# A change to a kernel

A Trainium2 kernel in raw Bass. Each change is traced through the code before it is run; then its result is given, and at the end why.

## The inputs

From the reference program:

~~~python
D_MODEL = 1024
BATCH = 1
SEQ = 128
DEPTH = 2
DEC_BATCH = 1
DEC_SEQ = 512
PAST_LEN = 128
GRID_W = 64
N_MIXERS = 2
N_ATTN_LAYERS = (DEPTH + N_MIXERS - 1) // N_MIXERS
N_POOL_LAYERS = DEPTH // N_MIXERS
N_HEADS = 8
N_KV_HEADS = 2
HEAD_DIM = 128
GROUP = N_HEADS // N_KV_HEADS
QKV_DIM = (N_HEADS + 2 * N_KV_HEADS) * HEAD_DIM
ROPE_AXIS_DIM = HEAD_DIM // 2
ROPE_THETA = 10000.0
Q_BLOCK = 128
POOL_WINDOWS = (2, 4, 8, 16)
N_POOL_GROUPS = 4
POOL_GROUP_DIM = D_MODEL // N_POOL_GROUPS
PEER_HEADS = 8
PEER_N_KEYS = 128
PEER_N_EXPERTS = PEER_N_KEYS * PEER_N_KEYS
PEER_TOPK = 16
PEER_QUERY_DIM = 256
PEER_HALF = PEER_QUERY_DIM // 2
PEER_BLOCK = 128
EPS = 1e-6
kernel_name = "hybrid_dit_gqa_pool_peer_step"
_drawn_inputs = setup_inputs
def setup_inputs(seed: int = 0) -> dict:
    key = jax.random.key(seed)
    ks = jax.random.split(key, 24)
    f32 = jnp.float32
    nrm = lambda k, shp: jax.random.normal(k, shp, f32)
    return {
        "x_prompt": nrm(ks[0], (BATCH, SEQ, D_MODEL)),
        "x_sample": nrm(ks[1], (DEC_BATCH, DEC_SEQ, D_MODEL)),
        "cache_k": nrm(ks[2], (DEC_BATCH, N_ATTN_LAYERS, PAST_LEN, N_KV_HEADS, HEAD_DIM)),
        "cache_v": nrm(ks[3], (DEC_BATCH, N_ATTN_LAYERS, PAST_LEN, N_KV_HEADS, HEAD_DIM)),
        "c": nrm(ks[4], (DEC_BATCH, D_MODEL)),
        "c_ctx": nrm(ks[5], (D_MODEL,)),
        "ada_w": nrm(ks[6], (DEPTH, D_MODEL, 6 * D_MODEL)) * (0.5 * D_MODEL ** -0.5),
        "ada_b": nrm(ks[7], (DEPTH, 6 * D_MODEL)) * 0.02,
        "norm_mix_g": 1.0 + 0.1 * nrm(ks[8], (DEPTH, D_MODEL)),
        "norm_ffn_g": 1.0 + 0.1 * nrm(ks[9], (DEPTH, D_MODEL)),
        "final_norm_g": 1.0 + 0.1 * nrm(ks[10], (D_MODEL,)),
        "attn_w_qkv": nrm(ks[11], (N_ATTN_LAYERS, D_MODEL, QKV_DIM)) * D_MODEL ** -0.5,
        "attn_q_norm_g": 1.0 + 0.1 * nrm(ks[12], (N_ATTN_LAYERS, HEAD_DIM)),
        "attn_k_norm_g": 1.0 + 0.1 * nrm(ks[13], (N_ATTN_LAYERS, HEAD_DIM)),
        "attn_w_o": nrm(ks[14], (N_ATTN_LAYERS, N_HEADS * HEAD_DIM, D_MODEL)) * (N_HEADS * HEAD_DIM) ** -0.5,
        "pool_w": nrm(ks[15], (N_POOL_LAYERS, N_POOL_GROUPS, POOL_GROUP_DIM, POOL_GROUP_DIM)) * POOL_GROUP_DIM ** -0.5,
        "pool_scale": 1.0 + 0.1 * nrm(ks[16], (N_POOL_LAYERS, D_MODEL)),
        "peer_wq": nrm(ks[17], (DEPTH, D_MODEL, PEER_HEADS * PEER_QUERY_DIM)) * D_MODEL ** -0.5,
        "peer_keys": nrm(ks[18], (DEPTH, PEER_HEADS, 2, PEER_N_KEYS, PEER_HALF)) * PEER_HALF ** -0.5,
        "peer_u": nrm(ks[19], (DEPTH, PEER_N_EXPERTS, D_MODEL)) * D_MODEL ** -0.5,
        "peer_v": nrm(ks[20], (DEPTH, PEER_N_EXPERTS, D_MODEL)),
    }
def setup_inputs(seed=0):
    import zlib
    import numpy as np
    out = dict(_drawn_inputs(seed))
    spreads = {}
    factors = {'attn_q_norm_g': 2.679}
    for name, (base, spread) in spreads.items():
        noise = np.random.default_rng([zlib.crc32(name.encode()), seed]).standard_normal(out[name].shape)
        drawn = base * np.exp(spread * noise) if base else spread * noise
        out[name] = __import__('jax').numpy.asarray(drawn.astype(out[name].dtype))
    for name, factor in factors.items():
        out[name] = (out[name] * factor).astype(out[name].dtype)
    return out
~~~

## The kernel

This version passes the check below. Parts that the changes do not touch are left out, as marked.

~~~python
from contextlib import ExitStack
import numpy as np
import concourse.bass as bass
from concourse import mybir
ALU = mybir.AluOpType
ACT = mybir.ActivationFunctionType
AX = mybir.AxisListType
F32 = mybir.dt.float32
U32 = mybir.dt.uint32
P = 128
D = 1024
K = D // P
DEPTH = 2
TS, TP = 512, 128
T = TS + TP
TILES = T // P
SEGS = ((0, TS), (TS, T))
NH, NKV, HD = 8, 2, 128
KT = (P + TS) // P
SCALE = HD ** -0.5
EPS = 1e-6
WINDOWS = (2, 4, 8, 16)
PH, NKEY, TOPK = 8, 128, 16
HP = 2 * PH
NE = NKEY * NKEY
CH = 512
NADA = 6 * D // CH
NMIX = 2 * D // CH
PAD = 8
PW = PAD + TS + 2 * PAD + TP + PAD
PSEG = ((PAD, PAD + TS), (3 * PAD + TS, 3 * PAD + T))
LOWEST = -3.0e38
RING = 4
ROWS = 8
ITERS = P // ROWS
GROUP = 4
GROUPS = NKEY // GROUP
ST = TS // P
TB = 64
HOT = 4
SLOTS = 4
TILE_ORDER = (TILES - 1,) + tuple(range(ST))
F32R = mybir.dt.float32r
O_C = 0
O_B = O_C + 2 * K
O_G = O_B + DEPTH * 6 * K
O_H = O_G + 5 * K
O_PS = O_H + 2
N_SMALL = O_PS + K
C_ID, C_ONE, C_ROT, C_IO = 0, P, 2 * P, 3 * P
N_CONST = 4 * P
ADA_FIRST = [(0, j) for j in range(NMIX)]
ADA_LATER = [(0, j) for j in range(NMIX, NADA)] + [(1, j) for j in range(NADA)]
def order_of_units():
    def ada(some, i):
        return ([(("ada",) + some[i], "A")] if i < len(some) else []) + ([(("adat",) + some[i - 1], "A")] if i else [])
    o = []
    for i in range(NMIX + 1):
        o += ada(ADA_FIRST, i)
    o += [(("norm", 0), "A")]
    for s in range(NH + NKV + 2):
        if s < NH + NKV:
            o.append((("proj", s), "A"))
        if 1 <= s < NH + NKV + 1:
            o.append((("hsum", s - 1), "A"))
        if s >= 2:
            o.append((("rot", s - 2), "D"))
    o += [(("v", t), "A") for t in range(TILES)]
    n_att = NH * TILES
    for n in range(n_att + 3):
        if n < n_att:
            o.append((("score", n), "A"))
        if n // 2 < len(ADA_LATER):
            o.append((("adat" if n % 2 else "ada",) + ADA_LATER[n // 2], "A"))
        if 2 <= n < n_att + 2:
            o.append((("pt", n - 2), "D"))
        if n >= 3 and (n - 3) % TILES == TILES - 1:
            o.append((("pv", (n - 3) // TILES), "A"))
    o += [(("wo", m), "D") for m in range(K)]
    for L in range(DEPTH):
        if L:
            o += [(("norm", 2), "A")]
            o += [(("pool", m), "D") for m in range(K)]
        o += [(("norm", 2 * L + 1), "A")]
        o += [(("wq", L, c), "A") for c in range(HP)]
        o += [(("htok", L), "A"), (("ob", L), "D")]
    o += [(("norm", 4), "A")]
    return o
def build(nc, ins, outs):
    xT_d, small_d, const_d, trig_d, inv_d, ck_d, cv_d, ada_d, qkv_d, wo_d, pw_d, wq_d, keys_d, u_d, v_d, uT_d = ins
    y_d, nk_d, nv_d = outs
    ORDER = order_of_units()
    A, Dn = {}, {}
    for name, cls in ORDER:
        table = A if cls == "A" else Dn
        table[name] = len(table)
    chunks = [(("ada",) + a, ("ada",) + a) for a in ADA_FIRST]
    chunks += [(("qkv", 0), ("proj", 3)), (("qkv", 1), ("proj", 7)), (("qkv", 2), ("v", TILES - 1))]
    chunks += [(("ada",) + a, ("ada",) + a) for a in ADA_LATER]
    chunks += [(("wo", 0), ("wo", 3)), (("wo", 1), ("wo", 7))]
    chunks += [(("wq", 0, i), ("wq", 0, 4 * i + 3)) for i in range(4)]
    chunks += [(("pool",), ("pool", K - 1))]
    chunks += [(("wq", 1, i), ("wq", 1, 4 * i + 3)) for i in range(4)]
    CN = {c[0]: n for n, c in enumerate(chunks)}
    with ExitStack() as ctx:
        def sb(name, shape, dt=F32, where=None):
            return (where or ctx).enter_context(nc.sbuf_tensor(name, shape, dt))
        def sem(name):
            return ctx.enter_context(nc.semaphore(name))
        bankA = [ctx.enter_context(nc.psum_tensor(f"bankA{i}", [P, 1024], F32)) for i in range(2)]
        bankD = [ctx.enter_context(nc.psum_tensor(f"bankD{i}", [P, 1024], F32)) for i in range(2)]
        gates_d = nc.dram_tensor("gates_scratch", [TS // TB, P, NKEY, TB], F32).ap()
        xT = sb("xT", [P, K, T])
        hT = sb("hT", [P, K, T])
        small = sb("small", [P, N_SMALL])
        const = sb("const", [P, N_CONST])
        epsb = sb("epsb", [P, 1])
        cs = sb("cs", [P, K, 2])
        mod = sb("mod", [P, DEPTH, 6, K, 2])
        amod = sb("amod", [P, DEPTH, 2, K, 2])
        idx = sb("idx", [P, P], U32)
        gate = sb("gate", [P, P])
        aval = sb("aval", [P, P])
        actg = sb("actg", [P, P])
        a8 = sb("a8", [P, ROWS])
        idxc = sb("idxc", [P, 2, RING], U32)
        ident = const[:, C_ID:C_ID + P]
        ones = const[:, C_ONE:C_ONE + P]
        rotp = const[:, C_ROT:C_ROT + P]
        iota = const[:, C_IO:C_IO + P]
        with ExitStack() as front:
            std = sb("std", [P, T], where=front)
            keys = sb("keys", [P, HP, NKEY], where=front)
            adar = sb("adar", [2, 2, CH], where=front)
            with ExitStack() as att:
                trig = sb("trig", [P, 2, TS], where=att)
                kA = sb("kA", [P, NKV, KT * P], where=att)
                kP = sb("kP", [P, NKV, P], where=att)
                vA = sb("vA", [P, KT, NKV * HD], where=att)
                vP = sb("vP", [P, NKV * HD], where=att)
                PTp = sb("PTp", [P, 2, P], where=att)
                prob = sb("prob", [P, 2, KT * P], where=att)
                qraw = sb("qraw", [P, 2, T], where=att)
                hsq = sb("hsq", [P, 2, T], where=att)
                hstd = sb("hstd", [P, 2, T], where=att)
                qn = sb("qn", [P, 2, TS], where=att)
                ropes = sb("ropes", [P, 2, TS], where=att)
                smx = sb("smx", [P, 2, 4], where=att)
                with ExitStack() as wide:
                    qT = sb("qT", [P, HP, T], where=wide)
                    wch = sb("wch", [P, 2, K * CH], where=wide)
                    sq = sb("sq", [P, K, T], where=wide)
                with ExitStack() as gb:
                    pickT = sb("pickT", [P, 3, P], where=gb)
                    hot = sb("hot", [P, SLOTS, 2, HOT, P], where=gb)
                    gbuf = sb("gbuf", [P, 2, NKEY, TB], where=gb)
            QT, OT = qT[:, 0:NH, :], qT[:, NH:2 * NH, :]
            PT = sq[:, :, :].rearrange("p k t -> p (k t)").rearrange("p (b j q) -> p b j q", b=2, j=KT)
            with ExitStack() as rt:
                sc = sb("sc", [P, 2, TILES, NKEY], where=rt)
                sc2 = sb("sc2", [P, 2, TILES, NKEY], where=rt)
                cand = sb("cand", [P, TILES, TOPK * TOPK], where=rt)
                cand2 = sb("cand2", [P, TILES, TOPK * TOPK], where=rt)
                mask = sb("mask", [P, 2, TILES, TOPK, TOPK], where=rt)
                top = sb("top", [P, 2, TILES, TOPK], where=rt)
                topi = sb("topi", [P, 2, TILES, TOPK], U32, where=rt)
                topf = sb("topf", [P, 2, TILES, TOPK], where=rt)
                csv = sb("csv", [P, TILES, TOPK], where=rt)
                csi = sb("csi", [P, TILES, TOPK], U32, where=rt)
                pick = sb("pick", [P, 2, TILES * TOPK], U32, where=rt)
                pickf = sb("pickf", [P, 2, TILES * TOPK], where=rt)
                i12 = sb("i12", [P, TILES, 2, PH * TOPK], where=rt)
                gt = sb("gt", [P, TILES, PH * TOPK], where=rt)
                gsum = sb("gsum", [P, TILES * PH], where=rt)
            with ExitStack() as pl:
                inv = sb("inv", [P, 4, T], where=pl)
                pad = sb("pad", [P, 3, 2, PW], where=pl)
        with ExitStack() as dn:
            hh = sb("hh", [P, K, TS], F32R, where=dn)
            hl = sb("hl", [P, K, TS], F32R, where=dn)
            uraw = sb("uraw", [P, 2, D], where=dn)
            uh = sb("uh", [P, 2, D], F32R, where=dn)
            ul = sb("ul", [P, 2, D], F32R, where=dn)
            vraw = sb("vraw", [P, 2, D], where=dn)
            vh = sb("vh", [P, GROUP, D], F32R, where=dn)
            vl = sb("vl", [P, GROUP, D], F32R, where=dn)
            wt = sb("wt", [P, 2, TS], where=dn)
            wh = sb("wh", [P, GROUP, TS], F32R, where=dn)
            wl = sb("wl", [P, GROUP, TS], F32R, where=dn)
            gp = sb("gp", [P, 2, TS // TB, 2, TB], where=dn)
            rows = sb("rows", [P, RING, D], where=dn)
            htok = sb("htok", [P, D], where=dn)
            acc = sb("acc", [P, 2, D], where=dn)
        abank = [bankA[i][:, 0:TS] for i in range(2)]
        obank = [bankD[i // 2][:, 512 * (i % 2):512 * (i % 2) + TS] for i in range(4)]
        small_ready = sem("small_ready")
        in_ready = sem("in_ready")
        att_in = sem("att_in")
        keys_ready = sem("keys_ready")
        inv_ready = sem("inv_ready")
        chunk_ready = [sem(f"chunk_ready{i}") for i in range(2)]
        row_ready = [sem(f"row_ready{i}") for i in range(RING)]
        a_full = sem("a_full")
        a_free = sem("a_free")
        d_full = sem("d_full")
        d_free = sem("d_free")
        cond_ready = sem("cond_ready")
        x_ready = sem("x_ready")
        sq_ready = sem("sq_ready")
        scaled = sem("scaled")
        h_ready = sem("h_ready")
        hsq_ready = sem("hsq_ready")
        qn_ready = sem("qn_ready")
        rope_done = sem("rope_done")
        negmax_ready = sem("negmax_ready")
        prob_ready = sem("prob_ready")
        pooled_ready = sem("pooled_ready")
        sc_full = sem("sc_full")
        sc_copied = sem("sc_copied")
        mask_ready = sem("mask_ready")
        mask_scaled = sem("mask_scaled")
        mask_done = sem("mask_done")
        sc_used = sem("sc_used")
        gexp_in = sem("gexp_in")
        gexp_out = sem("gexp_out")
        routed = sem("routed")
        pickT_full = sem("pickT_full")
        pickT_ready = sem("pickT_ready")
        hot_ready = sem("hot_ready")
        hotg_ready = sem("hotg_ready")
        g_full = sem("g_full")
        g_out = sem("g_out")
        stored = [sem(f"stored{i}") for i in range(2)]
        split_h = sem("split_h")
        h_split = sem("h_split")
# ... lines 236 to 264 left out
        def _(sp):
            def source(name):
                if name[0] == "ada":
                    return ada_d[name[1], name[2]]
                if name[0] == "qkv":
                    return qkv_d[name[1]]
                if name[0] == "wo":
                    return wo_d[name[1]]
                if name[0] == "wq":
                    return wq_d[name[1], name[2]]
                return pw_d
            def store_gates(L):
                for b in range(TS // TB):
                    n = L * (TS // TB) + b
                    sp.wait_ge(g_out, (n + 1) * (TB // HOT) + 2)
                    sp.dma_start(gates_d[b], gbuf[:, b % 2, :, :]).then_inc(stored[b % 2], 16)
            def expert_loads(L):
                def load_u(q, e, slot):
                    sp.wait_ge(ul_ready, q + 1)
                    sp.dma_start(uraw[:, slot, :], uT_d[L, bass.ds(e, 1)].rearrange("o p n -> (o p) n")).then_inc(uraw_ready[slot], 16)
                def group(g, last=False):
                    for c in range(GROUP):
                        e = g * GROUP + c
                        q = e + L * NKEY
                        sp.wait_ge(vl_ready, q + 1)
                        sp.dma_start(vraw[:, c % 2, :], v_d[L, bass.ds(e * P, P), :] if not last
                                     else v_d[L, e * P:(e + 1) * P, :]).then_inc(vraw_ready[c % 2], 16)
                        if c % 2 == 0:
                            s2 = c // 2
                            sp.wait_ge(wm_ready, q + 2)
                            src = gates_d[:, :, bass.ds(e, 2), :] if not last else gates_d[:, :, e:e + 2, :]
                            sp.dma_start(gp[:, s2, :, :, :].rearrange("p b i t -> p b (i t)"),
                                         src.rearrange("b p i t -> p b (i t)")).then_inc(gp_ready[s2], 16)
                        if not (last and c >= 2):
                            load_u(q + 2, e + 2, c % 2)
                sp.wait_ge(dense_begun, L + 1)
                load_u(L * NKEY, 0, 0)
                load_u(L * NKEY + 1, 1, 1)
                with sp.Fori(0, GROUPS - 1) as g:
                    group(g)
                group(GROUPS - 1, last=True)
            for i in range(2):
                sp.sem_inc(stored[i], 16)
            sp.dma_start(small[:, :], small_d).then_inc(small_ready, 16)
            for n, (name, last) in enumerate(chunks):
                if n >= 2 and name not in (("pool",), ("wq", 1, 0)):
                    u = chunks[n - 2][1]
                    if u in A:
                        sp.wait_ge(a_full, A[u] + 1)
                    else:
                        sp.wait_ge(d_full, Dn[u] + 1)
                src = source(name)
                sp.dma_start(wch[:, n % 2, 0:src.shape[1]], src).then_inc(chunk_ready[n % 2], 16)
                if n == 0:
                    sp.dma_start(const[:, :], const_d).then_inc(in_ready, 16)
                    sp.dma_start(xT[:, :, :], xT_d).then_inc(in_ready, 16)
                    sp.dma_start(trig[:, :, :], trig_d).then_inc(att_in, 16)
                    sp.dma_start(kA[:, :, 0:P], ck_d).then_inc(att_in, 16)
                    sp.dma_start(vA[:, 0, :], cv_d).then_inc(att_in, 16)
                    sp.dma_start(keys[:, :, :], keys_d[0]).then_inc(keys_ready, 16)
                if name == ("wo", 1):
                    sp.wait_ge(rope_done, NH + NKV)
                    sp.dma_start(nk_d, kP[:, :, :]).then_inc(out_done, 16)
                    sp.wait_ge(a_free, A[("v", TILES - 1)] + 1)
                    sp.dma_start(nv_d, vP[:, :]).then_inc(out_done, 16)
                if name == ("wq", 0, 3) or name == ("wq", 1, 3):
                    L = name[1]
                    store_gates(L)
                    expert_loads(L)
                    if L == 0:
                        sp.wait_ge(d_full, Dn[("ob", 0)] + 1)
                        sp.dma_start(keys[:, :, :], keys_d[1]).then_inc(keys_ready, 16)
                        sp.dma_start(inv[:, :, :], inv_d).then_inc(inv_ready, 16)
            for k in range(K):
                sp.wait_ge(y_ready, k + 1)
                sp.dma_start(y_d[:, k, :], hT[:, k, :]).then_inc(out_done, 16)
            sp.wait_ge(out_done, (2 + K) * 16)
        @block.gpsimd
        def _(pool):
            pool.sem_inc(hotg_ready, 1)
            for L in range(DEPTH):
                with pool.Fori(0, PH) as h:
                    pool.wait_ge(mask_ready, h + (L * PH + 1))
                    pool.sem_inc(pool_passed, 1)
                    for c in range(2):
                        last = pool.tensor_tensor(
                            mask[:, c, :, :, :], mask[:, c, :, :, :],
                            topf[:, c, :, :].unsqueeze(2).to_broadcast([P, TILES, TOPK, TOPK]), ALU.mult)
                    last.then_inc(mask_scaled, 1)
                    pool.wait_ge(mask_scaled, h + (L * PH + 1))
                    pool.sem_inc(pool_passed, 1)
                    for c in range(2):
                        last = pool.tensor_tensor(mask[:, c, :, :, 0:TOPK // 2], mask[:, c, :, :, 0:TOPK // 2],
                                                  mask[:, c, :, :, TOPK // 2:TOPK], ALU.add)
                    last.then_inc(mask_done, 1)
                with pool.Fori(1, TILES) as i:
# ... lines 361 to 390 left out
        def _(act):
# ... lines 392 to 394 left out
            def scores(L, c):
                n = L * HP + c
                if n >= 2:
                    act.wait_ge(sc_used, n // 2)
                act.wait_ge(sc_full, n + 1)
                act.copy(sc[:, c % 2, :, :], bankD[c % 2][:, 0:T].rearrange("p (t n) -> p t n", n=NKEY)
                         ).then_inc(sc_copied, 1)
# ... lines 402 to 415 left out
            def experts(L):
                def split_u(q, b):
                    act.wait_ge(a_done, q + 1)
                    act.sem_inc(act_passed, 1)
                    act.wait_ge(uraw_ready[b], q * 8 + (16 - 8 * b))
                    act.copy(uh[:, b, :], uraw[:, b, :]).then_inc(uh_ready, 1)
                def group(g, last=False):
                    for c in range(GROUP):
                        q = g * GROUP + (c + L * NKEY)
                        act.wait_ge(out_full, g * K + (L * GROUPS * K + 1))
                        act.sem_inc(act_passed, 1)
                        act.wait_ge(vraw_ready[c % 2], q * 8 + (16 - 8 * (c % 2)))
                        act.copy(vh[:, c, :], vraw[:, c % 2, :]).then_inc(vh_ready, 1)
                        act.wait_ge(wl_ready, q + 1)
                        act.sem_inc(act_passed, 1)
                        act.wait_ge(a_done, q + 3)
                        act.activation(wt[:, c % 2, :], abank[c % 2], ACT.Gelu).then_inc(gelu_ready, 1)
                        act.wait_ge(wm_ready, q + 5)
                        act.copy(wh[:, c, :], wt[:, c % 2, :]).then_inc(wh_ready, 1)
                        if not (last and c >= 2):
                            split_u(q + 2, c % 2)
                split_u(L * NKEY, 0)
                split_u(L * NKEY + 1, 1)
                with act.Fori(0, ITERS) as g:
                    group(g)
                act.wait_ge(u_done, L + 1)
                act.activation(actg[:, :], aval[:, :], ACT.Gelu).then_inc(gelu_done, 1)
                with act.Fori(ITERS, GROUPS - 1) as g:
                    group(g)
                group(GROUPS - 1, last=True)
            act.sem_inc(gelu_ready, 2)
            act.sem_inc(g_out, 2)
            for name, cls in ORDER:
# ... lines 449 to 452 left out
                kind = name[0]
                if kind == "norm":
                    i = name[1]
                    if i == 0:
                        act.wait_ge(in_ready, 32)
                        act.wait_ge(step, 1)
                    for k in range(K):
                        if i in (1, 3):
                            act.wait_ge(d_free, Dn[("wo", k) if i == 1 else ("pool", k | 1)] + 1)
                        elif i:
                            act.wait_ge(x_ready, (i // 2 - 1) * K + k + 1)
                        act.activation(sq[:, k, :], xT[:, k, :], ACT.Square).then_inc(sq_ready, 1)
                    act.wait_ge(a_full, n + 1)
                    act.activation(std[:, :], bank[:, 0:T], ACT.Sqrt, bias=epsb[:, 0:1],
                                   scale=1.0 / D).then_inc(a_free, 1)
# ... lines 468 to 475 left out
                    continue
                if kind in ("proj", "hsum") and name[1] >= 2:
                    act.wait_ge(qn_ready, name[1] - 1)
                if kind == "score":
# ... lines 480 to 482 left out
                if kind == "htok":
                    scores(name[1], HP - 1)
                    route_copies(name[1])
                    act.wait_ge(dense_begun, name[1] + 1)
                act.wait_ge(a_full, n + 1)
                if kind == "ada":
                    act.copy(adar[:, name[2] % 2, :], bank[0:2, 0:CH]).then_inc(a_free, 1)
                elif kind == "adat":
                    L, j = name[1:]
                    act.copy(mod[:, L, j // 2, 4 * (j % 2):4 * (j % 2) + 4, :],
# ... lines 493 to 508 left out
                elif kind == "pv":
                    act.copy(OT[:, name[1], :], bank[:, 0:T]).then_inc(a_free, 1)
                elif kind == "wq":
                    act.copy(qT[:, name[2], :], bank[:, 0:T]).then_inc(a_free, 1)
                    if name[2]:
# ... lines 514 to 518 left out
        def _(v):
            steps = [0]
            def then(ins):
                steps[0] += 1
                ins.then_inc(step, 1)
                v.wait_ge(step, steps[0])
            def modulation(L, j0, j1, norms):
                bias = small[:, O_B + L * 6 * K:O_B + (L + 1) * 6 * K].rearrange("p (j k) -> p j k", j=6)
                v.wait_ge(a_free, A[("adat", L, j1 * D // CH - 1)] + 1)
                then(v.tensor_tensor(mod[:, L, j0:j1, :, :], mod[:, L, j0:j1, :, :],
                                     bias[:, j0:j1].unsqueeze(3).to_broadcast([P, j1 - j0, K, 2]), ALU.add))
                for n in norms:
                    g0 = O_G + (2 * L + n) * K
                    then(v.scalar_tensor_tensor(out=amod[:, L, n, :, :], in0=mod[:, L, 3 * n + 1, :, :], scalar=1.0,
                                                in1=small[:, g0:g0 + K].unsqueeze(2).to_broadcast([P, K, 2]),
                                                op0=ALU.add, op1=ALU.mult))
                if L == 1:
                    then(v.tensor_tensor(mod[:, L, 2, :, :], mod[:, L, 2, :, :],
                                         small[:, O_PS:O_PS + K].unsqueeze(2).to_broadcast([P, K, 2]), ALU.mult))
            def norm(i):
                L, n = divmod(i, 2)
                v.wait_ge(a_free, A[("norm", i)] + 1)
                then(v.reciprocal(std[:, :], std[:, :]))
                for k in range(K):
                    for c, (a, b) in enumerate(((0, T),) if i == 4 else SEGS):
                        gain = small[:, O_G + 4 * K + k:O_G + 4 * K + k + 1] if i == 4 else amod[:, L, n, k, c:c + 1]
                        last = v.scalar_tensor_tensor(out=hT[:, k, a:b], in0=xT[:, k, a:b], scalar=gain,
                                                      in1=std[:, a:b], op0=ALU.mult, op1=ALU.mult)
                    last.then_inc(y_ready if i == 4 else scaled, 1)
            def update(name, m, gate_of, ra=0, segs=SEGS):
                n = Dn[name]
                v.wait_ge(d_full, n + 1)
                for a, b in segs:
                    c = 0 if a < TS else 1
                    last = v.scalar_tensor_tensor(out=xT[:, m, a:b], in0=bankD[n % 2][:, a:b],
                                                  scalar=mod[:, gate_of[0], gate_of[1], m, c:c + 1],
                                                  in1=xT[:, m, a:b], op0=ALU.mult, op1=ALU.add)
                last.then_inc(d_free, 1)
            def attention():
                v.wait_ge(att_in, 48)
                def head_norm(s):
                    b = s % 2
                    v.wait_ge(a_free, A[("hsum", s)] + 1)
                    then(v.reciprocal(hstd[:, b, :], hstd[:, b, :]))
                    g = small[:, O_H + (s >= NH):O_H + (s >= NH) + 1]
                    dst = QT[:, s, TS:T] if s < NH else kP[:, s - NH, :]
                    v.scalar_tensor_tensor(out=dst, in0=qraw[:, b, TS:T], scalar=g, in1=hstd[:, b, TS:T],
                                           op0=ALU.mult, op1=ALU.mult)
                    v.scalar_tensor_tensor(out=qn[:, b, :], in0=qraw[:, b, 0:TS], scalar=g, in1=hstd[:, b, 0:TS],
                                           op0=ALU.mult, op1=ALU.mult).then_inc(qn_ready, 1)
                def rotary(s):
                    n = Dn[("rot", s)]
                    v.wait_ge(qn_ready, s + 1)
                    if s:
                        v.wait_ge(rope_done, s)
                    v.tensor_tensor(ropes[:, 0, :], qn[:, s % 2, :], trig[:, 0, :], ALU.mult)
                    v.wait_ge(d_full, n + 1)
                    v.tensor_tensor(ropes[:, 1, :], bankD[n % 2][:, 0:TS], trig[:, 1, :], ALU.mult).then_inc(d_free, 1)
                    v.wait_ge(d_free, n + 1)
                    dst = QT[:, s, 0:TS] if s < NH else kA[:, s - NH, P:KT * P]
                    v.tensor_tensor(dst, ropes[:, 0, :], ropes[:, 1, :], ALU.add).then_inc(rope_done, 1)
# ... lines 580 to 584 left out
                def row_max(n):
                    w = KT * P if n % TILES < TILES - 1 else P
                    u = A[("score", n)]
                    if n >= 2:
                        v.wait_ge(prob_ready, n - 1)
                    v.wait_ge(a_full, u + 1)
                    then(v.tensor_reduce(smx[:, n % 2, 0:1], bankA[u % 2][:, 0:w], AX.X, ALU.max))
                    v.tensor_scalar(smx[:, n % 2, 1:2], smx[:, n % 2, 0:1], -SCALE, None, ALU.mult
                                    ).then_inc(negmax_ready, 1)
                def normalise(n):
                    w = KT * P if n % TILES < TILES - 1 else P
                    v.wait_ge(a_free, A[("score", n)] + 1)
                    then(v.reciprocal(smx[:, n % 2, 3:4], smx[:, n % 2, 2:3]))
                    v.tensor_scalar(prob[:, n % 2, 0:w], prob[:, n % 2, 0:w], smx[:, n % 2, 3:4], None, ALU.mult
                                    ).then_inc(prob_ready, 1)
                def keep_transposed(n):
                    h, t = divmod(n, TILES)
                    u = Dn[("pt", n)]
                    if t == 0 and h >= 2:
                        v.wait_ge(a_full, A[("pv", h - 2)] + 1)
                    v.wait_ge(d_full, u + 1)
                    if t < TILES - 1:
                        v.tensor_copy(PT[:, h % 2, :, t * P:(t + 1) * P],
                                      bankD[u % 2][:, 0:KT * P].rearrange("p (j q) -> p j q", q=P)).then_inc(d_free, 1)
                    else:
                        v.tensor_copy(PTp[:, h % 2, :], bankD[u % 2][:, 0:P]).then_inc(d_free, 1)
                for n in range(NH * TILES + 2):
                    if n < NH * TILES:
                        row_max(n)
                    if 1 <= n <= NH * TILES:
                        normalise(n - 1)
                    if n >= 2:
                        keep_transposed(n - 2)
                modulation(0, 2, 6, (1,))
                for m in range(K):
                    update(("wo", m), m, (0, 2))
            def pooling():
                v.wait_ge(inv_ready, 16)
                v.wait_ge(h_ready, 3 * K)
                then(v.memset(pad[:, :, :, :], 0.0))
                for j, win in enumerate(WINDOWS):
                    h2 = hT[:, 2 * j:2 * j + 2, :]
                    for c, (a, b) in enumerate(SEGS):
                        last = v.tensor_copy(pad[:, 0, :, PSEG[c][0]:PSEG[c][1]], h2[:, :, a:b])
                    then(last)
                    s, w, src = 1, PW, 0
                    while s < win:
                        w -= s
                        dst = 1 if src != 1 else 2
                        then(v.tensor_tensor(pad[:, dst, :, 0:w], pad[:, src, :, 0:w], pad[:, src, :, s:s + w], ALU.add))
                        s, src = 2 * s, dst
                    for c, (a, b) in enumerate(SEGS):
                        p0 = PSEG[c][0] - win // 2
                        last = v.tensor_tensor(sq[:, 2 * j:2 * j + 2, a:b], pad[:, src, :, p0:p0 + b - a],
                                               inv[:, j, a:b].unsqueeze(1).to_broadcast([P, 2, b - a]), ALU.mult)
                    then(last)
                    v.tensor_tensor(sq[:, 2 * j:2 * j + 2, :], sq[:, 2 * j:2 * j + 2, :], h2, ALU.subtract
                                    ).then_inc(pooled_ready, 1)
                for m in range(K):
                    update(("pool", m), m, (1, 2))
            def routing(L):
                base = steps[0]
# ... lines 647 to 649 left out
                def key_numbers(h):
                    v.wait_ge(mask_done, h + (L * PH + 1))
                    v.sem_inc(dve_passed, 1)
                    for c in range(2):
                        last = v.tensor_reduce(i12[:, :, c, bass.ds(h * TOPK, TOPK) if not isinstance(h, int)
                                                   else slice(h * TOPK, (h + 1) * TOPK)],
                                               mask[:, c, :, :, 0:TOPK // 2], AX.X, ALU.add)
                    return last
                def head(h, first=False):
                    done = [0]
                    def then_h(ins):
                        done[0] += 1
                        ins.then_inc(step, 1)
                        v.wait_ge(step, h * per_head + (base + done[0]))
                        v.sem_inc(dve_passed, 1)
                    sets = [(c, t) for c in range(2) for t in range(TILES)]
                    v.wait_ge(sc_copied, h * 2 + (L * HP + 2))
                    v.sem_inc(dve_passed, 1)
                    for c, t in sets:
# ... lines 669 to 734 left out
                v.tensor_copy(gate[:, :], gt[:, TILES - 1, :])
                i1, i2 = i12[:, TILES - 1, 0, :], i12[:, TILES - 1, 1, :]
                then(v.tensor_scalar(i1, i1, float(L * NKEY), None, ALU.add))
                v.scalar_tensor_tensor(out=idx[:, :], in0=i1, scalar=float(NKEY), in1=i2,
                                       op0=ALU.mult, op1=ALU.add).then_inc(idx_ready, 1)
                with v.Fori(1, TILES) as i:
# ... lines 741 to 760 left out
            def experts(L):
                def split_u(q, b):
                    v.wait_ge(uh_ready, q + 1)
                    v.tensor_tensor(ul[:, b, :], uraw[:, b, :], uh[:, b, :].bitcast(F32), ALU.subtract
                                    ).then_inc(ul_ready, 1)
                def u_row(g, r):
                    n = (g + L * 2 * ITERS) * (ROWS // RING) + r // RING
                    v.wait_ge(row_ready[r % RING], n * 16 + 16)
                    v.tensor_tensor_reduce(out=rows[:, r % RING, :], in0=rows[:, r % RING, :], in1=htok[:, :],
                                           scale=1.0, scalar=0.0, op0=ALU.mult, op1=ALU.add,
                                           accum_out=a8[:, r:r + 1]).then_inc(rows_free, 1)
                def v_row(g, r):
                    it = g - ITERS + (L * 2 + 1) * ITERS
                    v.wait_ge(row_ready[r % RING], (it * (ROWS // RING) + r // RING) * 16 + 16)
                    v.wait_ge(rows_free, it * ROWS + (RING + r - 1))
                    v.scalar_tensor_tensor(out=acc[:, r % 2, :], in0=rows[:, r % RING, :], scalar=a8[:, r:r + 1],
                                           in1=acc[:, r % 2, :], op0=ALU.mult, op1=ALU.add).then_inc(rows_free, 1)
                def group(g, row, last=False):
                    for c in range(GROUP):
                        q = g * GROUP + (c + L * NKEY)
                        v.wait_ge(gelu_ready, q + 3)
                        v.wait_ge(gp_ready[c // 2], (g + L * GROUPS) * 16 + 16)
                        w3 = wt[:, c % 2, :].rearrange("p (b t) -> p b t", t=TB)
                        v.tensor_tensor(w3, w3, gp[:, c // 2, :, c % 2, :], ALU.mult).then_inc(wm_ready, 1)
                        v.wait_ge(vh_ready, q + 1)
                        v.tensor_tensor(vl[:, c, :], vraw[:, c % 2, :], vh[:, c, :].bitcast(F32), ALU.subtract
                                        ).then_inc(vl_ready, 1)
                        v.wait_ge(wh_ready, q + 1)
                        v.tensor_tensor(wl[:, c, :], wt[:, c % 2, :], wh[:, c, :].bitcast(F32), ALU.subtract
                                        ).then_inc(wl_ready, 1)
                        if not (last and c >= 2):
                            split_u(q + 2, c % 2)
                    for m in range(K):
                        row(g, m)
                        r = g * K + (m + L * GROUPS * K)
                        v.wait_ge(acc_done, r + 1)
                        v.wait_ge(out_full, r + 2)
                        v.tensor_tensor(hT[:, m, 0:TS], obank[m % 4], hT[:, m, 0:TS], ALU.add).then_inc(acc_done, 1)
# ... lines 799 to 820 left out
                def v_group(g, last=False):
                    it = g - ITERS + (L * 2 + 1) * ITERS
                    v.wait_ge(rows_free, it * ROWS + RING)
                    i0 = (g - ITERS) * ROWS
                    v.tensor_copy(a8[:, :], actg[:, i0:i0 + ROWS] if last else actg[:, bass.ds(i0, ROWS)]
                                  ).then_inc(step, 1)
                    v.wait_ge(step, g - ITERS + (steps[0] + 1))
                    v.sem_inc(dve_passed, 1)
                    group(g, v_row, last)
                with v.Fori(ITERS, GROUPS - 1) as g:
                    v_group(g)
                v_group(GROUPS - 1, last=True)
                steps[0] += ITERS
                v.wait_ge(rows_free, RING + (L + 1) * 2 * P)
                v.tensor_tensor(acc[:, 0, :], acc[:, 0, :], acc[:, 1, :], ALU.add).then_inc(acc_ready, 1)
                v.wait_ge(acc_done, (L + 1) * GROUPS * K + K)
                n = Dn[("ob", L)]
                v.wait_ge(d_full, n + 1)
                for m in range(K):
                    last = v.scalar_tensor_tensor(out=xT[:, m, TS:T], in0=bankD[n % 2][:, m * P:(m + 1) * P],
                                                  scalar=mod[:, L, 5, m, 1:2], in1=xT[:, m, TS:T],
                                                  op0=ALU.mult, op1=ALU.add)
                    if m == K - 1:
                        last.then_inc(d_free, 1)
                    v.scalar_tensor_tensor(out=xT[:, m, 0:TS], in0=hT[:, m, 0:TS], scalar=mod[:, L, 5, m, 0:1],
                                           in1=xT[:, m, 0:TS], op0=ALU.mult, op1=ALU.add).then_inc(x_ready, 1)
                v.wait_ge(x_ready, (L + 1) * K)
            then(v.memset(epsb[:, :], EPS))
            v.sem_inc(rows_free, RING)
            v.sem_inc(ul_ready, 2)
            v.sem_inc(vl_ready, 2)
            v.sem_inc(wl_ready, 2)
            v.sem_inc(wm_ready, 4)
            v.sem_inc(acc_done, K)
            v.wait_ge(small_ready, 16)
            v.wait_ge(in_ready, 32)
            modulation(0, 0, 2, (0,))
            norm(0)
            attention()
            modulation(1, 0, 6, (0, 1))
            norm(1)
            routing(0)
            experts(0)
            norm(2)
            pooling()
            norm(3)
            routing(1)
            experts(1)
            norm(4)
        @block.tensor
        def _(pe):
            def chunk(name, cols=CH):
                n = CN[name]
                pe.wait_ge(chunk_ready[n % 2], 16 * (n // 2 + 1))
                return wch[:, n % 2, :].rearrange("p (k n) -> p k n", n=cols)
            def scores(L, c):
                if c == 0:
                    pe.wait_ge(d_free, Dn[("wo", K - 1) if L == 0 else ("pool", K - 1)] + 1)
                    pe.wait_ge(keys_ready, 16 * (L + 1))
                n = L * HP + c
                if n >= 2:
                    pe.wait_ge(sc_copied, n - 1)
                pe.wait_ge(a_free, A[("wq", L, c)] + 1)
                for t in range(TILES):
                    last = pe.matmul(bankD[c % 2][:, t * P:(t + 1) * P], qT[:, c, t * P:(t + 1) * P], keys[:, c, :],
                                     start=True, stop=True)
                last.then_inc(sc_full, 1)
            def gates(L):
                pe.wait_ge(routed, L + 1)
                pe.wait_ge(sc_copied, HP * (L + 1))
                for i in range(1, TILES):
                    t = TILE_ORDER[i]
# ... lines 893 to 908 left out
            def experts(L):
                def group(g):
                    for c in range(GROUP):
                        q = g * GROUP + (c + L * NKEY)
                        pe.wait_ge(gelu_ready, q + 1)
                        pe.wait_ge(ul_ready, q + 3)
                        bank = abank[c % 2]
                        for k in range(K):
                            hi, lo = uh[:, c % 2, k * P:(k + 1) * P], ul[:, c % 2, k * P:(k + 1) * P]
                            pe.matmul(bank, hi, hh[:, k, :], start=k == 0, stop=False)
                            pe.matmul(bank, hi, hl[:, k, :], start=False, stop=False)
                            last = pe.matmul(bank, lo, hh[:, k, :], start=False, stop=k == K - 1)
                        last.then_inc(a_done, 1)
                    def out(m, chunks):
                        for c in chunks:
                            hi, lo = vh[:, c, m * P:(m + 1) * P], vl[:, c, m * P:(m + 1) * P]
                            pe.matmul(obank[m % 4], hi, wh[:, c, :], start=c == 0, stop=False)
                            pe.matmul(obank[m % 4], hi, wl[:, c, :], start=False, stop=False)
                            last = pe.matmul(obank[m % 4], lo, wh[:, c, :], start=False, stop=c == GROUP - 1)
                        return last
                    q = g * GROUP + L * NKEY
                    r = g * K + L * GROUPS * K
                    pe.wait_ge(wl_ready, q + (GROUP - 1 + 2))
                    pe.wait_ge(vl_ready, q + (GROUP - 1 + 2))
                    for m in range(2):
                        pe.wait_ge(acc_done, r + (m + 1 + K - 4))
                        out(m, range(GROUP - 1))
                    pe.wait_ge(wl_ready, q + (GROUP + 2))
                    pe.wait_ge(vl_ready, q + (GROUP + 2))
                    for m in range(2):
                        out(m, (GROUP - 1,)).then_inc(out_full, 1)
                    for m in range(2, K):
                        pe.wait_ge(acc_done, r + (m + 1 + K - 4))
                        last = out(m, range(GROUP))
                        if m < K - 1:
                            last.then_inc(out_full, 1)
                    last.then_inc(out_full, 1)
                pe.wait_ge(h_split, L + 1)
                pe.wait_ge(split_h, L + 1)
                with pe.Fori(0, GROUPS) as g:
                    group(g)
                pe.wait_ge(acc_done, (L + 1) * GROUPS * K + K)
            pe.sem_inc(g_full, SLOTS)
            pe.sem_inc(a_done, 2)
            pe.sem_inc(out_full, 1)
            for name, cls in ORDER:
                kind = name[0]
                n = (A if cls == "A" else Dn)[name]
                bank = (bankA if cls == "A" else bankD)[n % 2]
                full = a_full if cls == "A" else d_full
                if kind == "htok":
                    scores(name[1], HP - 1)
                    gates(name[1])
                if kind == "ob":
                    experts(name[1])
                if n >= 2:
                    pe.wait_ge(a_free if cls == "A" else d_free, n - 1)
                if kind == "ada":
                    L, j = name[1:]
                    if j == 0 and L == 0:
                        pe.wait_ge(cond_ready, 1)
                    w = chunk(name)
                    for k in range(K):
                        last = pe.matmul(bank[0:2, 0:CH], cs[:, k, :], w[:, k, :], start=k == 0, stop=k == K - 1)
                elif kind == "adat":
                    pe.wait_ge(a_free, A[("ada",) + name[1:]] + 1)
                    pe.wait_ge(in_ready, 32)
                    for m in range(CH // P):
                        last = pe.transpose(bank[:, 2 * m:2 * m + 2], adar[:, name[2] % 2, m * P:(m + 1) * P],
                                            ident[0:2, 0:2])
                elif kind == "norm":
                    pe.wait_ge(in_ready, 32)
                    for k in range(K):
                        pe.wait_ge(sq_ready, name[1] * K + k + 1)
                        for a, b in SEGS:
                            last = pe.matmul(bank[:, a:b], ones, sq[:, k, a:b], start=k == 0, stop=k == K - 1)
                elif kind in ("proj", "wq"):
                    c = name[-1]
                    w = chunk(("qkv", c // 4) if kind == "proj" else ("wq", name[1], c // 4))
                    for k in range(K):
                        if c == 0:
                            pe.wait_ge(h_ready, (0 if kind == "proj" else 1 + 2 * name[1]) * K + k + 1)
                        for a, b in SEGS:
                            last = pe.matmul(bank[:, a:b], w[:, k, (c % 4) * P:(c % 4 + 1) * P], hT[:, k, a:b],
                                             start=k == 0, stop=k == K - 1)
                elif kind == "hsum":
                    pe.wait_ge(hsq_ready, name[1] + 1)
                    for a, b in SEGS:
                        last = pe.matmul(bank[:, a:b], ones, hsq[:, name[1] % 2, a:b], start=True, stop=True)
                elif kind == "rot":
                    pe.wait_ge(qn_ready, name[1] + 1)
                    last = pe.matmul(bank[:, 0:TS], rotp, qn[:, name[1] % 2, :], start=True, stop=True)
                elif kind == "v":
                    t = name[1]
                    w = chunk(("qkv", 2))
                    for k in range(K):
                        last = pe.matmul(bank[:, 0:NKV * HD], hT[:, k, t * P:(t + 1) * P], w[:, k, NKV * HD:CH],
                                         start=k == 0, stop=k == K - 1)
                elif kind == "score":
# ... lines 1008 to 1031 left out
                elif kind == "wo":
                    m = name[1]
                    pe.wait_ge(a_free, A[("pv", NH - 1)] + 1)
                    w = chunk(("wo", m // 4))
                    for h in range(NH):
                        for a, b in SEGS:
# ... lines 1038 to 1046 left out
                elif kind == "pool":
                    m = name[1]
                    pe.wait_ge(pooled_ready, m // 2 + 1)
                    w = chunk(("pool",), 256)
                    for k in range(2):
                        for a, b in SEGS:
                            last = pe.matmul(bank[:, a:b], w[:, 2 * (m // 2) + k, (m % 2) * P:(m % 2 + 1) * P],
                                             sq[:, 2 * (m // 2) + k, a:b], start=k == 0, stop=k == 1)
                last.then_inc(full, 1)
                if kind == "wq" and name[2]:
                    scores(name[1], name[2] - 1)
def shape_constants():
# ... lines 1059 to 1081 left out
def kernel(x_prompt, x_sample, cache_k, cache_v, c, c_ctx, ada_w, ada_b, norm_mix_g, norm_ffn_g,
# ... lines 1083 to 1099 left out
    cv = np.ascontiguousarray(arr["cache_v"][0, 0]).reshape(P, NKV * HD)
    ada = np.stack([rows(w, CH) for w in arr["ada_w"]])
    qkv = rows(arr["attn_w_qkv"][0], CH)
    wo = rows(arr["attn_w_o"][0], CH)
    pw = np.ascontiguousarray(arr["pool_w"][0].reshape(4, 2, P, 256).transpose(2, 0, 1, 3)).reshape(P, 2048)
    wq = np.stack([rows(w, CH) for w in arr["peer_wq"]])
    keys = np.ascontiguousarray(arr["peer_keys"].reshape(DEPTH, HP, NKEY, P).transpose(0, 3, 1, 2))
    uT = np.ascontiguousarray(arr["peer_u"].reshape(DEPTH, NKEY, P, K, P).transpose(0, 1, 4, 3, 2)
                              ).reshape(DEPTH, NKEY, P, D)
    ins = dict(xT=xT, small=small, const=const, trig=trig, inv=inv, ck=ck, cv=cv, ada=ada, qkv=qkv, wo=wo, pw=pw,
               wq=wq, keys=keys, u=arr["peer_u"], v=arr["peer_v"], uT=uT)
    outs = dict(yT=(P, K, T), nk=(P, NKV, P), nv=(P, NKV * HD))
    nc = _bacc.Bacc("TRN2", target_bir_lowering=False, num_devices=1)
    in_aps = [nc.dram_tensor("in_" + n, a.shape, F32, kind="ExternalInput").ap() for n, a in ins.items()]
    out_aps = [nc.dram_tensor("out_" + n, s, F32, kind="ExternalOutput").ap() for n, s in outs.items()]
# ... lines 1115 to 1121 left out
~~~

## The check

Each version is built for the chip and then run in the instruction-level simulator with its race detector on. The run must end, and the outputs must be finite and agree with the reference within bounds. A version can fail by a data race, a semaphore race, a deadlock, NaN or inf, wrong values, a read of memory that it has not written, or a refusal by the build. The simulator fills memory that was never written with NaN and refuses most reads of bytes that still belong to an earlier tile.

## Change 1, to the kernel above

~~~diff
--- before.py
+++ after.py
@@ -50,7 +50,8 @@
 C_ID, C_ONE, C_ROT, C_IO = 0, P, 2 * P, 3 * P
 N_CONST = 4 * P
 ADA_FIRST = [(0, j) for j in range(NMIX)]
-ADA_LATER = [(0, j) for j in range(NMIX, NADA)] + [(1, j) for j in range(NADA)]
+ADA_MID = [(0, j) for j in range(NMIX, 5 * D // CH)]
+ADA_LATER = [(0, j) for j in range(5 * D // CH, NADA)] + [(1, j) for j in range(NADA)]
 def order_of_units():
     def ada(some, i):
         return ([(("ada",) + some[i], "A")] if i < len(some) else []) + ([(("adat",) + some[i - 1], "A")] if i else [])
@@ -70,8 +71,8 @@
     for n in range(n_att + 3):
         if n < n_att:
             o.append((("score", n), "A"))
-        if n // 2 < len(ADA_LATER):
-            o.append((("adat" if n % 2 else "ada",) + ADA_LATER[n // 2], "A"))
+        if n % 6 < 2 and n // 6 < len(ADA_MID):
+            o.append((("adat" if n % 6 else "ada",) + ADA_MID[n // 6], "A"))
         if 2 <= n < n_att + 2:
             o.append((("pt", n - 2), "D"))
         if n >= 3 and (n - 3) % TILES == TILES - 1:
@@ -82,7 +83,10 @@
             o += [(("norm", 2), "A")]
             o += [(("pool", m), "D") for m in range(K)]
         o += [(("norm", 2 * L + 1), "A")]
-        o += [(("wq", L, c), "A") for c in range(HP)]
+        for c in range(HP):
+            o.append((("wq", L, c), "A"))
+            if L == 0 and c:
+                o += ada(ADA_LATER, c - 1)
         o += [(("htok", L), "A"), (("ob", L), "D")]
     o += [(("norm", 4), "A")]
     return o
@@ -96,7 +100,7 @@
         table[name] = len(table)
     chunks = [(("ada",) + a, ("ada",) + a) for a in ADA_FIRST]
     chunks += [(("qkv", 0), ("proj", 3)), (("qkv", 1), ("proj", 7)), (("qkv", 2), ("v", TILES - 1))]
-    chunks += [(("ada",) + a, ("ada",) + a) for a in ADA_LATER]
+    chunks += [(("ada",) + a, ("ada",) + a) for a in ADA_MID]
     chunks += [(("wo", 0), ("wo", 3)), (("wo", 1), ("wo", 7))]
     chunks += [(("wq", 0, i), ("wq", 0, 4 * i + 3)) for i in range(4)]
     chunks += [(("pool",), ("pool", K - 1))]
@@ -155,6 +159,7 @@
                     hot = sb("hot", [P, SLOTS, 2, HOT, P], where=gb)
                     gbuf = sb("gbuf", [P, 2, NKEY, TB], where=gb)
             QT, OT = qT[:, 0:NH, :], qT[:, NH:2 * NH, :]
+            adaw = sq[:, :, :].rearrange("p k t -> p (k t)")[:, 0:K * CH]
             PT = sq[:, :, :].rearrange("p k t -> p (k t)").rearrange("p (b j q) -> p b j q", b=2, j=KT)
             with ExitStack() as rt:
                 sc = sb("sc", [P, 2, TILES, NKEY], where=rt)
@@ -204,6 +209,7 @@
         a_free = sem("a_free")
         d_full = sem("d_full")
         d_free = sem("d_free")
+        adaw_ready = sem("adaw_ready")
         cond_ready = sem("cond_ready")
         x_ready = sem("x_ready")
         sq_ready = sem("sq_ready")
@@ -303,10 +309,19 @@
                 with sp.Fori(0, GROUPS - 1) as g:
                     group(g)
                 group(GROUPS - 1, last=True)
+            def load_later(i0, i1):
+                for i in range(i0, i1):
+                    sp.wait_ge(a_full, A[("ada",) + ADA_LATER[i - 1] if i else ("norm", 1)] + 1)
+                    L, j = ADA_LATER[i]
+                    sp.dma_start(adaw, ada_d[L, j]).then_inc(adaw_ready, 16)
             for i in range(2):
                 sp.sem_inc(stored[i], 16)
             sp.dma_start(small[:, :], small_d).then_inc(small_ready, 16)
             for n, (name, last) in enumerate(chunks):
+                if name == ("wq", 0, 2):
+                    load_later(0, 4)
+                if name == ("wq", 0, 3):
+                    load_later(4, 8)
                 if n >= 2 and name not in (("pool",), ("wq", 1, 0)):
                     u = chunks[n - 2][1]
                     if u in A:
@@ -329,6 +344,8 @@
                     sp.dma_start(nv_d, vP[:, :]).then_inc(out_done, 16)
                 if name == ("wq", 0, 3) or name == ("wq", 1, 3):
                     L = name[1]
+                    if L == 0:
+                        load_later(8, len(ADA_LATER))
                     store_gates(L)
                     expert_loads(L)
                     if L == 0:
@@ -615,7 +632,7 @@
                         normalise(n - 1)
                     if n >= 2:
                         keep_transposed(n - 2)
-                modulation(0, 2, 6, (1,))
+                modulation(0, 2, 5, (1,))
                 for m in range(K):
                     update(("wo", m), m, (0, 2))
             def pooling():
@@ -857,9 +874,10 @@
             modulation(0, 0, 2, (0,))
             norm(0)
             attention()
-            modulation(1, 0, 6, (0, 1))
             norm(1)
             routing(0)
+            modulation(0, 5, 6, ())
+            modulation(1, 0, 6, (0, 1))
             experts(0)
             norm(2)
             pooling()
@@ -967,7 +985,11 @@
                     L, j = name[1:]
                     if j == 0 and L == 0:
                         pe.wait_ge(cond_ready, 1)
-                    w = chunk(name)
+                    if (L, j) in ADA_LATER:
+                        pe.wait_ge(adaw_ready, 16 * (ADA_LATER.index((L, j)) + 1))
+                        w = adaw.rearrange("p (k n) -> p k n", n=CH)
+                    else:
+                        w = chunk(name)
                     for k in range(K):
                         last = pe.matmul(bank[0:2, 0:CH], cs[:, k, :], w[:, k, :], start=k == 0, stop=k == K - 1)
                 elif kind == "adat":
~~~

### Trace

**Step 1. The hunks.**
1. `ADA_MID` = (0,4)…(0,9), 6 entries; `ADA_LATER` = (0,10),(0,11),(1,0)…(1,11), 14 entries.
2. Attention carries only `ADA_MID`, at n%6 of 0 and 1.
3. The wq units of layer 0 carry `ADA_LATER`.
4. `chunks` loses the later entries.
5. `adaw` names the first 4096 floats per partition of `sq`.
6. New semaphore `adaw_ready`.
7. `load_later` on the SP queue, before chunks (wq,0,2) and (wq,0,3), and after the latter.
8. Vector: `modulation(0,2,5,(1,))`; `modulation(0,5,6,())` and `modulation(1,0,6,(0,1))` move behind `routing(0)`.
9. PE: "ada" takes its weights from `adaw` for later entries.

**Step 2. Units and chunks.** Mid: `n // 6 < 6` gives ada at n=0,6,…,30 and adat at 1,7,…,31; all six pairs exist. Later: c=1 gives ada 0; c=2 gives ada 1, adat 0; c=14 gives ada 13, adat 12; c=15 gives adat 13. All 14 are complete before "htok". Chunk (wq,0,0) moves from index 4+3+20+2=29 to 15. That is 14 fewer, so slot parity is kept, and `16 * (n // 2 + 1)` recomputes the count. The first mid chunk, n=7, waits for proj 7, the last user of chunk 5; wo 0 (n=13) waits for ada (0,8). Each name resolves in `CN` or in `ADA_LATER`.

**Step 3. Can SP and PE block each other?** Before chunk (wq,0,2), `load_later(0, 4)` waits in turn on norm 1, ada 0, ada 1, ada 2. The last follows wq c=3, whose chunk 0 is already issued. `load_later(4, 8)` ends by waiting on ada 6, which follows c=7; chunk 1 was issued long before. `load_later(8, 14)` runs after the dma of chunk 3 and ends by waiting on ada 12, behind c=13, whose chunk 3 is issued. In every trip the awaited unit needs only chunks and `adaw` loads that precede the wait. `store_gates` comes after the last load, and nothing before it needs the store. No cycle here.

**Step 4. Is `adaw` overwritten while read?** Load i waits for `a_full` of ada i-1, raised by the last of its eight matmuls; the Trainium skill's TensorE page has matmuls complete in program order, so all eight reads are over. Load 0 waits for norm 1's `a_full`; PE had waited on `sq_ready` for each Square, so ScalarE's writes and PE's reads of `sq` are both behind it. `PT`, the other view of `sq`, was last read by pv, before wo and hence norm 1. One transfer is in flight at a time, so 16·(i+1) on `adaw_ready` is met only by load i and its predecessors, as the DMA page's warning about shared semaphores requires.

**Step 5. Overlays on those bytes.** From the front's base: std 2560, keys 8192, adar 4096, then att 46112 bytes, so `qT` starts at 60960, `wch` at 101920, `sq` at 134688. `adaw` covers 134688 to 151072.
- rt totals 42400 bytes from 14848, ending at 57248. It is clear of `adaw` and of `adar`.
- `gbuf` starts at 60960+17920=78880 and ends at 144416, so it overlaps `adaw`. PE's `gates` comes after ada 13 and `scores(name[1], HP - 1)` in program order; gate data made from those matmuls therefore follows the last read. The exact writes are left out.
- In dn, `rows` is 126976 to 143360, `htok` 143360 to 147456, `acc` 147456 to 155648: all touch `adaw`. `idx_ready` follows all heads, and the last head needs `sc_copied` of score 15, which PE issues after ada 13. `htok` is copied after its own `a_full`. The place of the first write of `acc` is left out; in printed lines it appears only in `experts`, behind the new modulation, which waits for adat (1,11).

**Step 6. `adar` lives longer; is it trampled?** It sits at 10752 to 14848, inside the future `hh`. `hh` also covers `keys`, read by score 15 in PE's program after adat 13, and `sc` in rt, so a writer of `hh` that respects those bytes also follows adat 13. The writer itself is left out. Slots: ada j+2 overwrites `adar[:, j % 2]` only after its own `a_full`, and PE places adat j before ada j+2 (c=2: ada 1, adat 0; c=3: ada 2). (0,10),(0,11),(1,0) alternate parity. Closed.

**Step 7. PSUM banks.** New units use `bankA[n % 2]` with `pe.wait_ge(..., n - 1)`, so unit n-2 is freed. "wq" waits for the same count. `scores` uses `bankD`. In attention, consecutive scores with no ada between them still wait for the softmax two scores back: score n needs the ScalarE release of unit n-2, which needs `row_max(n-2)`, and Vector issues that two trips earlier. None of these waits points forwards. ScalarE's wait lines for "score" are left out; the old order score n, ada, pt n-2 gave `a_full` of score n no guarantee about pt n-2 either, so removing the ada unit removes no such order.

**Step 8. Does the moved modulation feed its readers in time?** `modulation(0,2,5,(1,))` waits on adat index 5·1024/512-1=9, at n=31, so `mod` rows 2, 3, 4 are whole; `amod` for norm 1 uses `mod` row 4, chunks 8 and 9. Row 5 is first read at the end of `experts(0)`, after `modulation(0,5,6,())`, which waits for (0,11). `mod[:, 1]` and `amod[:, 1]` are first needed by norm 2. ScalarE's copies write rows disjoint from those in use, and Vector waits on `a_free` before rewriting each row. `norm(1)` loses the wait for (1,11), but holds its own `a_free` wait for norm 1, which is later in ScalarE's order than everything in attention.

**Step 9. Step counts and engine cycles.** `routing(0)` takes `base = steps[0]` when it is built, so five fewer steps ahead of it shift consistently; `experts` reads `steps[0]` after the moved calls. ScalarE waits only for step 1 in the printed lines. Vector's new waits follow routing; ScalarE reaches adat 13 before `htok`, needing PE, and PE needs SP loads, ScalarE's releases and Vector's `d_free` of wo 7, which comes in `attention`, ahead of routing. ScalarE's `scores` may wait for `sc_used`, which routing supplies before the modulation. No circle.

**Step 10. Operand legality.** `adaw.rearrange("p (k n) -> p k n", n=CH)` splits 4096 as 8×512, the same layout as a `wch` slot, in SBUF with dim 0 the partition. The DMA destination [128,4096] matches `ada_d[L, j]`. Both sides are fp32.

**Step 11. Weighing.** No fault emerges from the printed lines. The riskiest new access is the DMA into `adaw` over `sq`; it is closed by `sp.wait_ge(a_full, A[("ada",) + ADA_LATER[i - 1] if i else ("norm", 1)] + 1)`. The remaining doubt is a left-out early write to `acc` or `hh`. The forecast is that the version passes.

Verdict before the run: it passes the check (chance of passing: 87 in 100).

### Result

The version passed the check. It also gave the right result on a Trainium2 chip.

## Why change 1 passed

A near version was refused by the build:

~~~text
AssertionError: ran out of SBUF while allocating tensor sq (dt.float32[128, 8, 640]); need 20480B, have 14848B (base=214496, top=229344)
  line 1138, in kernel: build(nc, in_aps, out_aps)
  line 157, in build: sq = sb("sq", [P, K, T], where=wide)
  line 111, in sb: return (where or ctx).enter_context(nc.sbuf_tensor(name, shape, dt))
~~~

From that version to this one:

~~~diff
--- before.py
+++ after.py
@@ -137,5 +137,4 @@
             keys = sb("keys", [P, HP, NKEY], where=front)
             adar = sb("adar", [2, 2, CH], where=front)
-            adaw = sb("adaw", [P, K * CH], where=front)
             with ExitStack() as att:
                 trig = sb("trig", [P, 2, TS], where=att)
@@ -161,4 +160,5 @@
                     gbuf = sb("gbuf", [P, 2, NKEY, TB], where=gb)
             QT, OT = qT[:, 0:NH, :], qT[:, NH:2 * NH, :]
+            adaw = sq[:, :, :].rearrange("p k t -> p (k t)")[:, 0:K * CH]
             PT = sq[:, :, :].rearrange("p k t -> p (k t)").rearrange("p (b j q) -> p b j q", b=2, j=KT)
             with ExitStack() as rt:
@@ -312,12 +312,15 @@
             def load_later(i0, i1):
                 for i in range(i0, i1):
-                    if i:
-                        sp.wait_ge(a_full, A[("ada",) + ADA_LATER[i - 1]] + 1)
+                    sp.wait_ge(a_full, A[("ada",) + ADA_LATER[i - 1] if i else ("norm", 1)] + 1)
                     L, j = ADA_LATER[i]
-                    sp.dma_start(adaw[:, :], ada_d[L, j]).then_inc(adaw_ready, 16)
+                    sp.dma_start(adaw, ada_d[L, j]).then_inc(adaw_ready, 16)
             for i in range(2):
                 sp.sem_inc(stored[i], 16)
             sp.dma_start(small[:, :], small_d).then_inc(small_ready, 16)
             for n, (name, last) in enumerate(chunks):
+                if name == ("wq", 0, 2):
+                    load_later(0, 4)
+                if name == ("wq", 0, 3):
+                    load_later(4, 8)
                 if n >= 2 and name not in (("pool",), ("wq", 1, 0)):
                     u = chunks[n - 2][1]
@@ -326,8 +329,4 @@
                     else:
                         sp.wait_ge(d_full, Dn[u] + 1)
-                if name == ("wq", 0, 2):
-                    load_later(0, 4)
-                if name == ("wq", 0, 3):
-                    load_later(4, 8)
                 src = source(name)
                 sp.dma_start(wch[:, n % 2, 0:src.shape[1]], src).then_inc(chunk_ready[n % 2], 16)
@@ -989,5 +988,5 @@
                     if (L, j) in ADA_LATER:
                         pe.wait_ge(adaw_ready, 16 * (ADA_LATER.index((L, j)) + 1))
-                        w = adaw[:, :].rearrange("p (k n) -> p k n", n=CH)
+                        w = adaw.rearrange("p (k n) -> p k n", n=CH)
                     else:
                         w = chunk(name)
~~~

The most breakable place is the new buffer. `adaw = sq[:, :, :].rearrange("p k t -> p (k t)")[:, 0:K * CH]` borrows 16384 of the 20480 bytes per partition of `sq`. The near version gave it a tensor of its own in `front`, and the build stopped at `sq`: need 20480, have 14848 (229344 − 214496), so 5632 short. Without those 16384 bytes `sq` starts at 198112 and ends at 218592. The message settles this part.

Sharing brings an ordering duty. `("norm", 1)` in the `sp.wait_ge(a_full, …)` holds load 0 until PE has finished reading the squares; each later load waits for the previous "ada" unit. The rule, from the code and the TensorE page (matmuls complete in program order), is that this count follows the last read.

A second risk is the SP queue. PE meets "ada" 0 after wq c=1. The near version placed `load_later(0, 4)` behind the slot wait for `("wq", 0, 3)`, a later unit, so SP and PE would likely have waited on each other: not run, since the build refused first. Here the load precedes that wait.

Early writers of `acc` and `hh` are left out; the pass found no race there, and the chip result was right.

The trace in hindsight. Steps 3 and 4 decided it: SP loads precede every wait they feed, and `adaw` is overwritten only after its readers. Step 9 is false in "five fewer steps ahead of it": the moved `modulation(1, 0, 6, (0, 1))` makes four `then` calls (bias, two norms, `O_PS`), and `modulation(0, 2, 5, (1,))` still makes two, so four fewer. Its conclusion stands, since `base = steps[0]` follows the count. The byte offsets in steps 5 and 6 recount correctly. Steps 5, 6 and 7 rested partly on left-out writers of `gbuf`, `acc` and `hh` and on ScalarE's "score" waits; the passing run shows no race or deadlock there in the simulator, and the chip run gave right values.

To carry over. When a new load borrows a buffer in place of its own space, check that its wait follows the last read of the old contents, and that the load stands in its queue ahead of any wait on a unit that comes after its consumer.
